# A change to a kernel

A Trainium2 kernel in raw Bass for eight cores. Each change is traced through the code before it is run; then its result is given, and at the end why.

## The inputs

From the reference program:

~~~python
D_MODEL = 1024
BATCH = 8
SEQ = 2048
DEPTH = 2
DEC_BATCH = 128
DEC_SEQ = 1
PAST_LEN = 16384
N_MIXERS = 2
N_RET_LAYERS = (DEPTH + 1) // 2
N_MLP_LAYERS = DEPTH // 2
RET_HEADS = 4
RET_DK = D_MODEL // RET_HEADS
RET_DV = 2 * RET_DK
RET_QKW = RET_HEADS * RET_DK
RET_VW = RET_HEADS * RET_DV
RET_CHUNK = 128
ROPE_BASE = 10000.0
MLP_WIDTH = 2 * D_MODEL
MLP_GROUPS = 8
MLP_GW = MLP_WIDTH // MLP_GROUPS
MLP_CHUNK = 128
ALPHA = (2 * DEPTH) ** 0.25
BETA = (8 * DEPTH) ** -0.25
LN_EPS = 1e-5
def setup_inputs(seed: int = 0) -> dict:
    key = jax.random.key(seed)
    ks = jax.random.split(key, 16)
    f32 = jnp.float32
    x_prompt = jax.random.normal(ks[0], (BATCH, SEQ, D_MODEL), f32)
    x_sample = jax.random.normal(ks[1], (DEC_BATCH, DEC_SEQ, D_MODEL), f32)
    state_ret = 0.05 * jax.random.normal(ks[2], (N_RET_LAYERS, DEC_BATCH, RET_HEADS, RET_DK, RET_DV), f32)
    ln_gain = 1.0 + 0.01 * jax.random.normal(ks[3], (DEPTH, D_MODEL), f32)
    ln_bias = 0.01 * jax.random.normal(ks[4], (DEPTH, D_MODEL), f32)
    ret_scale = jnp.concatenate([
        jnp.full((2 * RET_QKW,), D_MODEL ** -0.5, f32),
        jnp.full((RET_VW,), BETA * D_MODEL ** -0.5, f32),
        jnp.full((RET_VW,), D_MODEL ** -0.5, f32)])
    w_in_ret = jax.random.normal(ks[5], (N_RET_LAYERS, D_MODEL, 2 * RET_QKW + 2 * RET_VW), f32) * ret_scale
    gn_gain_ret = 1.0 + 0.01 * jax.random.normal(ks[6], (N_RET_LAYERS, RET_VW), f32)
    w_out_ret = BETA * RET_VW ** -0.5 * jax.random.normal(ks[7], (N_RET_LAYERS, RET_VW, D_MODEL), f32)
    mlp_scale = jnp.concatenate([
        jnp.full((MLP_WIDTH,), BETA * D_MODEL ** -0.5, f32),
        jnp.full((2 * MLP_WIDTH,), D_MODEL ** -0.5, f32)])
    w_in_mlp = jax.random.normal(ks[8], (N_MLP_LAYERS, D_MODEL, 3 * MLP_WIDTH), f32) * mlp_scale
    ln_gain_mlp = 1.0 + 0.01 * jax.random.normal(ks[9], (N_MLP_LAYERS, MLP_WIDTH), f32)
    ln_bias_mlp = 0.01 * jax.random.normal(ks[10], (N_MLP_LAYERS, MLP_WIDTH), f32)
    w_spatial = MLP_CHUNK ** -0.5 * jax.random.normal(ks[11], (N_MLP_LAYERS, MLP_GROUPS, MLP_CHUNK, MLP_CHUNK), f32)
    b_spatial = 1.0 + 0.01 * jax.random.normal(ks[12], (N_MLP_LAYERS, MLP_GROUPS, MLP_CHUNK), f32)
    w_out_mlp = BETA * MLP_WIDTH ** -0.5 * jax.random.normal(ks[13], (N_MLP_LAYERS, MLP_WIDTH, D_MODEL), f32)
    return {'x_prompt': x_prompt, 'x_sample': x_sample, 'state_ret': state_ret,
            'ln_gain': ln_gain, 'ln_bias': ln_bias,
            'w_in_ret': w_in_ret, 'gn_gain_ret': gn_gain_ret, 'w_out_ret': w_out_ret,
            'w_in_mlp': w_in_mlp, 'ln_gain_mlp': ln_gain_mlp, 'ln_bias_mlp': ln_bias_mlp,
            'w_spatial': w_spatial, 'b_spatial': b_spatial, 'w_out_mlp': w_out_mlp}
~~~

## The kernel

This version passes the check below. Parts that the changes do not touch are left out, as marked.

~~~python
import math
from contextlib import ExitStack
import numpy as np
import concourse.bass as bass
import concourse.mybir as mybir
from concourse.bass_utils import run_bass_kernel_spmd
F32 = mybir.dt.float32
BF16 = mybir.dt.bfloat16
AF = mybir.ActivationFunctionType
ALU = mybir.AluOpType
T = 2048
D = 1024
H = 4
TB = 512
NB = T // TB
NCH = TB // 128
NU = H * NB
NG = NU * NCH
NS = 16
# ... lines 20 to 23 left out
def _consts():
# ... lines 25 to 28 left out
    c['ident'] = np.eye(128, dtype=f32)
# ... lines 30 to 44 left out
    c['cs_s'] = np.ascontiguousarray(np.broadcast_to(np.cos(angs).astype(f32)[None, :], (NS, 128)))
    c['sn_s'] = np.ascontiguousarray(np.broadcast_to(np.sin(angs).astype(f32)[None, :], (NS, 128)))
# ... lines 47 to 50 left out
    c['dk16'] = (np.eye(NS, dtype=f32) / 16.0)
# ... lines 52 to 54 left out
CONST_SHAPES = {
    'ident': [128, 128], 'mask16': [128, 512], 'kdec16': [128, 4], 'crossb': [128, 512],
    'cosT': [128, T], 'sinT': [128, T], 'cs_s': [NS, 128], 'sn_s': [NS, 128], 'causal': [128, 128],
    'dmask': [128, NS * NS], 'dk16': [NS, NS],
}
IN_SHAPES = {
    'x': [T, D], 'xT': [NB, 128, 8, TB], 'xs': [NS, D], 'xsT': [128, 8, NS], 'st': [NS, H, 256, 512],
    'w1': [16, 128, 4096], 'w2': [16, 128, 4096],
    'ln_gain': [2, D], 'ln_bias': [2, D], 'gncol': [128, 16], 'glcol': [128, 16], 'blcol': [128, 16],
    'lgm': [1, 2048], 'lbm': [1, 2048], 'wsT': [128, 1024], 'bsp': [1, 1024], 'ws00': [1, 8], 'bs0': [1, 8],
# ... lines 65 to 68 left out
def build_program(gl, g1):
    nc = bass.Bass("TRN2", target_bir_lowering=False)
    di = {}
    for n, s in list(IN_SHAPES.items()) + list(CONST_SHAPES.items()):
        di[n] = nc.dram_tensor(n, s, F32, kind="ExternalInput").ap()
    do = {n: nc.dram_tensor(n, s, F32, kind="ExternalOutput").ap() for n, s in OUT_SHAPES.items()}
    gscr = nc.dram_tensor("gscr", [16, 128, 16, 128], BF16).ap()
    x1scr = nc.dram_tensor("x1scr", [16, 128, D], F32).ap()
    with ExitStack() as es:
# ... lines 78 to 82 left out
        XT = at("XT", at0, [128, NB, 8, TB], BF16)
        slab0 = at0 + 32768
        slab = [at(f"slab{i}", slab0 + i * 8192, [128, 4096], BF16) for i in range(6)]
        col = [slab[i][:].rearrange("p (i k n) -> p i k n", i=4, k=8) for i in range(6)]
        row8 = [v3(slab[i][:], 8) for i in range(6)]
        row4 = [v3(slab[i][:], 4) for i in range(6)]
        p0 = slab0 + 6 * 8192
        c0 = p0 + 28672
        identb = at("identb", c0, [128, 128], BF16)
# ... lines 92 to 125 left out
        on = [at(f"on{i}", a0 + 27136 + 2048 * i, [128, 512], F32) for i in range(2)]
# ... lines 127 to 131 left out
        csn = at("csn", b0, [NS, 256], F32)
        dk16 = at("dk16", b0 + 1024, [NS, 16], F32)
# ... lines 134 to 152 left out
        YT = at("YT", a0 + 43008, [128, 16, 1024], BF16)
# ... lines 154 to 163 left out
        wb8 = at("wb8", a0 + 94464, [NS, 16], F32)
# ... lines 165 to 170 left out
        cst_ld = sem("cst_ld")
        id_ld = sem("id_ld")
        xT_ld = [sem(f"xT_ld{b}") for b in range(NB)]
        q0_ld = [sem(f"q0_ld{i}") for i in range(4)]
        slab_ld = [sem(f"slab_ld{i}") for i in range(6)]
# ... lines 176 to 185 left out
        sc_ld = sem("sc_ld")
# ... lines 187 to 270 left out
        def slab_need(i):
            if i == 0:
                return None
            return slab_ld[i % 6], 16 * (i // 6 + (0 if i % 6 == 0 else 1))
        ugs = []
        for hf in range(2):
# ... lines 277 to 322 left out
        def tensor_program(pe):
# ... lines 324 to 334 left out
            def transposes(bk, src, n, np_, full):
                pv = v3(bankb[bk][:, 0:n * np_], n)
                for i in range(n):
                    ins = pe.transpose(pv[:, i, :], src[0:np_, i * 128:(i + 1) * 128], identb[:np_, :np_])
                ins.then_inc(full, 1)
            def proj(n, i):
# ... lines 341 to 343 left out
                if h == 0 and i == 0:
                    pe.wait_ge(xT_ld[b], 32 if b == 0 else 16)
                if b == 0 and h == 0 and i < 4:
                    pe.wait_ge(q0_ld[i], 16)
                elif b == 0 and i == 0:
                    need(slab_need(s))
                elif b == 0 and i == 4:
                    need(slab_need(s + 1))
                for k in range(8):
                    if i < 4:
                        ins = pe.matmul(pt, col[s % 6][:, i, k, :], XT[:, b, k, :], start=(k == 0), stop=(k == 7))
                    else:
                        ins = pe.matmul(pt, XT[:, b, k, (i - 4) * 128:(i - 3) * 128], row8[(s + 1) % 6][:, k, :],
                                        start=(k == 0), stop=(k == 7))
                ins.then_inc(pj_full, 1)
            def gate(g):
                h, b, c = g // 16, g // 4 % 4, g % 4
                pt = take(('sg', g), next_bank('ring', RING))
                if g % 16 == 0:
                    need(slab_need(3 * h + 2))
                for k in range(8):
                    ins = pe.matmul(pt, XT[:, b, k, c * 128:(c + 1) * 128], row8[(3 * h + 2) % 6][:, k, :], start=(k == 0), stop=(k == 7))
                ins.then_inc(sg_full, 1)
            def scores(g):
                m, c = divmod(g, 4)
                par, cs = m % 2, slice(c * 128, (c + 1) * 128)
                pt = take(('sc', g), X)
                if c == 0:
                    pe.wait_ge(rope_pool, 4 * m + 4)
                for dt in range(2):
# ... lines 374 to 379 stand in the diff
            def update(g):
                m, c = divmod(g, 4)
                p0, p1 = take(('pu', g), X), take(('pu', g), Y)
                pe.wait_ge(kd_act, g + 1)
                pe.wait_ge(vh_act, g + 1)
                pe.matmul(p0, kd[g % 2][:, 0:128], vh[m % 2][:, c, :], start=True, stop=True)
                pe.matmul(p1, kd[g % 2][:, 128:256], vh[m % 2][:, c, :], start=True, stop=True).then_inc(pu_full, 1)
            def ret_out(g):
                m, c = divmod(g, 4)
                pt = take(('po', g), PO)
                first = g % 16 == 0
                pe.wait_ge(sc_dve, g + 1)
                ins = pe.matmul(pt, scb[g % 2][:], vh[m % 2][:, c, :], start=True, stop=first)
                if not first:
                    pe.wait_ge(qs_pool, n_qs(g))
                    pe.wait_ge(sbf_act, n_sbf(g - 1))
                    for dt in range(2):
                        ins = pe.matmul(pt, qs[g % 2][:, dt, :], Sbf[(g - 1) % 2][:, dt, :], start=False, stop=(dt == 1))
                ins.then_inc(po_full, 1)
            def gated(g):
                take(('gT', g), Z)
                pe.wait_ge(gt_pool, g + 1)
                transposes(Z, gt[g % 2], 4, 128, gT_full)
            def sample_proj(i, w, src):
                pt = take(('sp', i), next_bank('ring', RING))
                for k in range(8):
                    ins = pe.matmul(pt[0:NS, :], XTs[:, k, :], w(k), start=(k == 0), stop=(k == 7))
# ... lines 407 to 437 left out
                pe.wait_ge(sgt_pool, h + 1)
                transposes(Z, gts[:, h * 512:(h + 1) * 512], 4, NS, strn_full)
            def out_proj(k, nh, banks):
                tc = k % 16
                pt = take(('o', k, nh), next_bank('ring', banks))
                if k < 16:
                    if nh == 0:
                        pe.wait_ge(gi_ld[k % 3], 16 * (k // 3 + 1))
                    src, cs, s = gTi[k % 3], slice(0, 128), 12
                else:
                    src, cs, s = YT, slice(tc % 8 * 128, tc % 8 * 128 + 128), 28 + 16 * (tc // 8)
                for t in range(16):
                    if k % 8 == 0 and nh == 0 and t % 4 == 0 and k != 8:
                        need(slab_need(s + t // 4))
                    if k >= 16 and k % 8 == 0 and nh == 0:
                        hf = k // 8 - 2
                        pe.wait_ge(yt_pool, ugq[(hf, t // 4, t % 4, 1)] + 1)
                    ins = pe.matmul(pt, src[:, t, cs], row4[(s + t // 4) % 6][:, t % 4, nh * 512:(nh + 1) * 512],
                                    start=(t == 0), stop=(t == 15))
                ins.then_inc(o_full, 1)
            def flush(tc):
                take(('fl', tc), Z)
                pe.wait_ge(xb_act, tc + 1)
                transposes(Z, xb[tc % 2], 8, 128, fl_full)
            def sample_out(i, src, s, banks):
                pt = take(('sy', i), next_bank('ring', banks))
                for t in range(16):
# ... lines 465 to 471 stand in the diff
                    if g >= 0:
                        scores(g)
                        gate(g)
                        update(g)
                    if n < NU:
                        proj(n, order(n)[2 * c])
                    else:
                        out_proj(c, 0, RING)
                    if g >= 0:
                        outer(g)
# ... lines 482 to 490 stand in the diff
                    if n == NU and c > 0:
                        flush(c - 1)
                    if n < NU:
                        proj(n, order(n)[2 * c + 1])
                    else:
                        out_proj(c, 1, RING)
                    if g > 0:
                        gated(g - 1)
            for tc in range(4, 16):
                if tc == 4:
                    read_out(NG - 1)
                if tc == 6:
                    sample_gated(3)
                if tc == 8:
                    pe.wait_ge(strn_dve, strn_no[('g', 3)] + 1)
                    for i in range(2):
                        sample_out(i, gTs, 12, RING + (PO,))
                if tc == 11:
                    take(('strn', 'x', 0), Z)
                    pe.wait_ge(sxb_act, 1)
                    transposes(Z, xsb, 8, NS, strn_full)
                if tc == 12:
                    pe.wait_ge(ones_pool, 1)
                    pe.wait_ge(set_dve, 1)
                    for i in range(2):
                        pt = take(('set', i), (X, Y)[i])
                        pe.matmul(pt, onesb[:], wsTb[:, i * 4:(i + 1) * 4, :].rearrange("p a b -> p (a b)"),
# ... lines 518 to 523 left out
            for hf in range(2):
                for s in range(4):
                    sl = 16 + 16 * hf + s
                    need(slab_need(sl))
                    for j in range(8):
# ... lines 529 to 534 left out
                        for k in range(8):
                            ins = pe.matmul(pt, XT[:, tc // 4, k, tc % 4 * 128:tc % 4 * 128 + 128], row8[sl % 6][:, k, :],
# ... lines 537 to 553 left out
                for u in ugs:
# ... lines 555 to 558 left out
                    for kind, sl, full in (('u', su, u_full), ('g', sgl, g_full)):
                        pt = take((kind,) + u, next_bank('ug', (0, 1, 2, 3)))
                        if t == 0 and bl == 0:
                            need(slab_need(sl))
                        for k in range(8):
                            if t < 4:
                                ins = pe.matmul(pt, col[sl % 6][:, t, k, :], XT[:, 2 * hf + bl, k, :], start=(k == 0), stop=(k == 7))
                            else:
                                ins = pe.matmul(pt[0:NS, :], XTs[:, k, :], col[sl % 6][:, :, k, :], start=(k == 0), stop=(k == 7))
                        ins.then_inc(full, 1)
                    if late is not None:
                        mix(late)
                    late = u if t < 4 else None
                    if t == 3 and bl == 1 and fg > 0 and hf == 1:
                        take(('strn', 'y', fg - 1), Z)
                        pe.wait_ge(yt_pool, ugq[(1, fg - 1, 4, 0)] + 1)
                        transposes(Z, ysb[:, (fg - 1) * 512:fg * 512], 4, NS, strn_full)
                if late is not None:
                    mix(late)
                for j in range(8):
                    k = 16 + 8 * hf + j
                    if hf == 1 and j == 1:
                        take(('strn', 'y', 3), Z)
                        pe.wait_ge(yt_pool, len(ugs))
                        transposes(Z, ysb[:, 1536:2048], 4, NS, strn_full)
                    if hf == 1 and j == 2:
                        pe.wait_ge(strn_dve, strn_no[('y', 3)] + 1)
                        for i in range(2, 4):
                            sample_out(i, yTs, 44, (0, 1, 2, 3))
# ... lines 588 to 596 stand in the diff
            def gate(g):
                act.wait_ge(sg_full, g + 1)
                if g >= 3:
                    act.wait_ge(gt_pool, g - 2)
                act.activation(sg[g % 3][:], bank[home[('sg', g)]], AF.Silu).then_inc(sg_act, 1)
            def state(g):
                if g % 16 == 15:
                    return
                act.wait_ge(s_dve, g + 1)
                if g >= 2:
                    act.wait_ge(po_full, g)
                act.activation(Sbf[g % 2][:], S32[g // 16][:], AF.Copy).then_inc(sbf_act, 1)
            def values(n, i):
                act.wait_ge(pj_full, n_pj(n, i))
                if n >= 2:
                    act.wait_ge(po_full, 4 * (n - 1))
                act.activation(vh[n % 2][:, i - 4, :], bank[home[('pj', n, i)]], AF.Copy).then_inc(vh_act, 1)
            def sample_state(w):
                h, u = divmod(w, NS)
                act.wait_ge(ss_dve, w + 1)
                act.dma_start(out=do['ss'][u, h].rearrange("(dt p) e -> p dt e", p=128), in_=stu[w % 4][:]).then_inc(st_st[w % 4], 16)
                if w >= 2:
                    act.wait_ge(spos_full, w - 1)
                act.activation(s1b[w % 2][:], stu[w % 4][:], AF.Copy).then_inc(s1_act, 1)
            def normal(g):
                act.wait_ge(rstd_pool, g + 1)
                if g >= 2:
                    act.wait_ge(gt_pool, g - 1)
                act.activation(on[g % 2][:], bank[PO], AF.Identity, scale=mvt[g % 4][:, 2:3], bias=mvt[g % 4][:, 3:4]).then_inc(on_act, 1)
            def sample_in(h):
                for k in range(3):
                    i = 3 * h + k
                    act.wait_ge(sp_full, i + 1)
                    src = bank[home[('sp', i)]][0:NS, :]
                    if k == 0:
                        if h > 0:
                            act.wait_ge(qkb_dve, h)
                        act.activation(sqk[:], src, AF.Copy).then_inc(sp_act, 1)
                    elif k == 1:
                        if h >= 2:
                            act.wait_ge(su_full, NS * (h - 1))
                        act.activation(vsb[h % 2][:], src, AF.Copy).then_inc(sp_act, 1)
                    else:
                        if h >= 2:
                            act.wait_ge(sgt_pool, h - 1)
                        act.activation(ssg[h % 2][:], src, AF.Silu).then_inc(sp_act, 1)
            def sample_normal(h):
                act.wait_ge(srstd_pool, h + 1)
                if h > 0:
                    act.wait_ge(sgt_pool, h)
                act.activation(son[:], bank[SPOS][0:NS, :], AF.Identity, scale=smvt[:, 2:3], bias=smvt[:, 3:4]).then_inc(son_act, 1)
            def x1_bf16(k):
                act.wait_ge(ln_dve, k + 1)
                if k >= 2:
                    act.wait_ge(fl_full, k - 1)
                act.activation(xb[k % 2][:], R[k % 4][:], AF.Copy).then_inc(xb_act, 1)
            def x1_T(tc):
                act.wait_ge(fl_full, tc + 1)
                b, c = divmod(tc, 4)
                act.activation(XT[:, b, :, c * 128:(c + 1) * 128], v3(bankb[Z], 8), AF.Copy).then_inc(fl_act, 1)
            for n in range(NU + 1):
                for c in range(NCH):
                    g = 4 * (n - 1) + c
                    ia, ib = order(min(n, NU - 1))[2 * c:2 * c + 2]
                    if g >= 0:
                        keys(g)
                        if g > 0:
                            normal(g - 1)
                        gate(g)
                        state(g)
                    if n % 4 == 1 and n > 4 and c == 1:
                        sample_normal(n // 4 - 1)
                    if n < NU and ia >= 4:
# ... lines 670 to 676 stand in the diff
                    if n == NU and c > 0:
                        x1_bf16(c - 1)
                        x1_T(c - 1)
            normal(NG - 1)
            for tc in range(4, 16):
                x1_bf16(tc - 1)
                if tc == 5:
                    sample_normal(3)
                if tc == 10:
                    act.wait_ge(sln_dve, 1)
                    act.activation(xsb[:], Rs[:], AF.Copy).then_inc(sxb_act, 1)
                x1_T(tc - 1)
            x1_bf16(15)
            for hf in range(2):
                for s in range(4):
                    for j in range(8):
                        if hf == 0 and s == 0 and j == 2:
                            x1_T(15)
                        i = 32 * hf + 8 * s + j
                        act.wait_ge(v_full, i + 1)
                        if 8 * s + j >= 3:
                            act.wait_ge(gv_dve, i - 2)
                        elif hf == 1:
                            act.wait_ge(yt_pool, 32)
                        act.activation(gelu[i % 3][:], bank[home[('v', hf, s, j)]], AF.Gelu).then_inc(gv_act, 1)
                    if hf == 1:
                        act.wait_ge(sp_full, 13 + s)
# ... lines 704 to 706 left out
                        act.activation(gvs[:, s * 512:(s + 1) * 512], bank[home[('sp', 12 + s)]][0:NS, :], AF.Gelu).then_inc(sp_act, 1)
                for u in ugs:
                    if u[0] != hf:
                        continue
                    q = ugq[u]
                    np_ = 128 if u[2] < 4 else NS
                    act.wait_ge(u_full, q + 1)
                    if u[1:] == (0, 0, 0):
                        act.wait_ge(gv_dve, 32 * (hf + 1))
                    if q >= 3:
                        act.wait_ge(yt_pool, q - 2)
                    act.activation(gelu[q % 3][:np_, :], bank[home[('u',) + u]][:np_, :], AF.Gelu).then_inc(gu_act, 1)
                    act.wait_ge(g_full, q + 1)
                    if q >= 2:
                        act.wait_ge(p_dve, q - 1)
                    act.activation(tanh[q % 2][:np_, :], bank[home[('g',) + u]][:np_, :], AF.Tanh, scale=0.5).then_inc(th_act, 1)
            for i in range(4):
                act.wait_ge(st_st[i], 16 * NG // 4)
        def vector_program(dve):
            seq = [0]
            def step(ins):
                ins.then_inc(dve_seq, 1)
                seq[0] += 1
                return seq[0]
            def stats(srcs, outs):
                for o, s in zip(outs, srcs):
                    last = step(dve.bn_stats(o, s))
# ... lines 734 to 739 stand in the diff
            def state(g):
                dve.wait_ge(pu_full, g + 1)
                h = g // 16
                s = S32[h][:].rearrange("p a b -> p (a b)")
                if g % 16 == 0:
                    if h == 3:
                        dve.wait_ge(sp_st, 16)
                    dve.tensor_copy(s, pair).then_inc(s_dve, 1)
                else:
                    dve.wait_ge(sbf_act, n_sbf(g - 1))
                    dve.scalar_tensor_tensor(s, s, gl[h], pair, ALU.mult, ALU.add).then_inc(s_dve, 1)
            def rope(n, i):
                p = bank[home[('pj', n, i)]]
                j = 2 * n + i // 2
                dve.wait_ge(pj_full, n_pj(n, i))
                if i == 0:
                    dve.wait_ge(cs_ld[n % 2], 32 * (n // 2 + 1))
                for kk, tab in ((0, cosb), (1, sinb)) if i % 2 == 0 else ((2, sinb), (3, cosb)):
                    x = 4 * j + kk
                    if x >= 6:
                        jo, ko = divmod(x - 6, 4)
                        dve.wait_ge(rope_pool, 2 * jo + (1 if ko in (0, 2) else 2))
                    ins = dve.tensor_tensor(ropet[x % 6][:], p, tab[n % 2][:], ALU.mult)
                ins.then_inc(rope_dve, 1)
            def ret_stats(g):
                dve.wait_ge(po_full, g + 1)
                if g >= 4:
# ... lines 767 to 782 left out
            cs2 = csn[:, 0:128].unsqueeze(1).to_broadcast([NS, 2, 128])
            sn2 = csn[:, 128:256].unsqueeze(1).to_broadcast([NS, 2, 128])
            def sample_rope(h):
                dve.wait_ge(sp_act, 3 * h + 1)
                dve.wait_ge(dve_seq, seq[0])
                if h == 0:
                    dve.wait_ge(sc_ld, 80)
# ... lines 790 to 834 left out
                last = step(dve.bn_stats(lstt[k % 4][:, nh, :], r))
                if nh == 1:
                    dve.wait_ge(dve_seq, last)
                    dve.bn_aggr(lmvt[k % 4][:, 0:2], lstt[k % 4][:]).then_inc(lmv_dve, 1)
            def layer_norm(r, mv, gain, bias, mv_ready, rstd_ready, done):
                dve.wait_ge(mv_ready[0], mv_ready[1])
                m = step(dve.scalar_tensor_tensor(r, r, mv[:, 0:1], gain, ALU.subtract, ALU.mult))
                dve.wait_ge(dve_seq, m)
                dve.wait_ge(rstd_ready[0], rstd_ready[1])
                dve.scalar_tensor_tensor(r, r, mv[:, 2:3], bias, ALU.mult, ALU.add).then_inc(done, 1)
            def normal(k):
                if k == 0:
                    dve.wait_ge(lnb_ld, 32)
                elif k == 16:
                    dve.wait_ge(lnb_ld, 64)
                layer_norm(R[k % 4][:], lmvt[k % 4][:], lnb[:, 0, :], lnb[:, 1, :], (lmv_dve, k + 1), (lrstd_pool, k + 1), ln_dve)
            def sample_residual(li):
                for nh in range(2):
                    i = 2 * li + nh
                    r = Rs[:, nh * 512:(nh + 1) * 512]
                    dve.wait_ge(sy_full, i + 1)
                    if li == 0:
                        dve.wait_ge(xs_ld, 16)
                    else:
                        dve.wait_ge(sxb_act, 1)
                    dve.scalar_tensor_tensor(r, r, ALPHA, bank[home[('sy', i)]][0:NS, :], ALU.mult, ALU.add).then_inc(sy_dve, 1)
                dve.wait_ge(sy_dve, 2 * li + 2)
                stats([Rs[:, 0:512], Rs[:, 512:1024]], [sstt[:, 0, :], sstt[:, 1, :]])
# ... lines 863 to 869 stand in the diff
                    ia, ib = order(min(n, NU - 1))[2 * c:2 * c + 2]
                    if g >= 0:
                        masked(g)
                        state(g)
                    if n == NU and c > 0:
                        normal(c - 1)
                    if g > 1:
                        gated(g - 2)
                    if n == NU:
                        residual(c, 0)
                    if g >= 0:
                        sample_state(g)
                        ret_stats(g)
                    if n % 4 == 1 and n > 4 and c == 0:
# ... lines 884 to 892 stand in the diff
                        rope(n, ib)
                    elif n == NU:
                        residual(c, 1)
            normal(3)
            gated(NG - 2)
            for tc in range(4, 16):
                if tc == 6:
                    sample_gated(3)
                if tc == 8:
                    sample_residual(0)
                if tc == 11:
                    dve.wait_ge(strn_full, strn_no[('x', 0)] + 1)
                    dve.tensor_copy(XTs[:], v3(bankb[Z][:, 0:8 * NS], 8)).then_inc(strn_dve, 1)
                    dve.wait_ge(set_ld, 48)
                    dve.wait_ge(po_full, NG)
                    dve.tensor_tensor(wsTb[:], wsTf[:], causal[:].unsqueeze(1).to_broadcast([128, 8, 128]), ALU.mult).then_inc(set_dve, 1)
                    m = step(dve.tensor_scalar(bsb[:], bsb[:], 0.5, None, ALU.mult))
                    m = step(dve.tensor_scalar(glcol[:], glcol[:], 0.5, None, ALU.mult))
                    m = step(dve.tensor_scalar(blcol[:], blcol[:], 0.5, None, ALU.mult))
                if tc == 13:
                    dve.wait_ge(dve_seq, m)
                    dve.wait_ge(sp_st, 16 * H)
                    for i in range(2):
                        dve.wait_ge(set_full, i + 1)
                        for gi in range(4 * i, 4 * i + 4):
                            for ft in (2 * gi, 2 * gi + 1):
                                dve.scalar_tensor_tensor(cbT[:, ft, :], bank[(X, Y)[i]][:, gi % 4 * 128:(gi % 4 + 1) * 128], blcol[:, ft:ft + 1],
                                                         bsb[:, gi, :], ALU.mult, ALU.add).then_inc(set_dve, 1)
# ... lines 921 to 926 left out
            for hf in range(2):
# ... lines 928 to 954 left out
                def finish(u):
# ... lines 956 to 968 left out
                    else:
                        if u[1] == 0:
                            dve.wait_ge(mv_st, 16)
                            g3 = gvs[:].rearrange("p (a b) -> p a b", a=8)
                            a = step(dve.tensor_tensor(g3, g3, wb8[:, 0:8].unsqueeze(2).to_broadcast([NS, 8, 256]), ALU.mult))
                            dve.wait_ge(dve_seq, a)
                            a = step(dve.tensor_tensor(g3, g3, wb8[:, 8:16].unsqueeze(2).to_broadcast([NS, 8, 256]), ALU.add))
# ... lines 976 to 998 left out
                for j in range(8):
                    k = 16 + 8 * hf + j
                    if hf == 1 and j == 1:
                        no = strn_no[('y', 3)]
                        dve.wait_ge(strn_full, no + 1)
                        dve.tensor_copy(yTs[:, 12:16, :], v3(bankb[Z][:, 0:4 * NS], 4)).then_inc(strn_dve, 1)
                    if hf == 1 and j == 2:
                        sample_residual(1)
                    for nh in range(2):
                        residual(k, nh)
                    normal(k)
        def gpsimd_program(pool):
            seq = [0]
            def step(ins):
                ins.then_inc(pool_seq, 1)
                seq[0] += 1
                pool.wait_ge(pool_seq, seq[0])
            def rstd(mv, np_, done, neg):
                step(pool.tensor_scalar(mv[:np_, 2:3], mv[:np_, 1:2], EPS, None, ALU.add))
                ins = pool.tensor_tensor(mv[:np_, 2:3], mv[:np_, 2:3], mhalf[:np_, :], ALU.pow)
                if neg:
                    step(ins)
                    ins = pool.tensor_scalar(mv[:np_, 3:4], mv[:np_, 0:1], mv[:np_, 2:3], -1.0, ALU.mult, ALU.mult)
                ins.then_inc(done, 1)
            def load_slab(i):
                if i >= 48:
                    return
                if i >= 6:
# ... lines 1027 to 1037 stand in the diff
                dst = (qT if i == 0 else kT)[par]
                pool.wait_ge(rope_dve, 4 * n + 2 * i + 2)
                if n >= 2:
                    pool.wait_ge(po_full, 4 * (n - 1))
                pool.tensor_tensor(dst[:, 0, :], ropet[x % 6][:], ropet[(x + 2) % 6][:], ALU.subtract).then_inc(rope_pool, 1)
                pool.tensor_tensor(dst[:, 1, :], ropet[(x + 3) % 6][:], ropet[(x + 1) % 6][:], ALU.add).then_inc(rope_pool, 1)
            def scaled(g):
                if g % 16 == 0:
                    return
                m, c = divmod(g, 4)
                h = g // 16
                pool.wait_ge(rope_pool, 4 * m + 2)
                if g >= 2:
                    pool.wait_ge(po_full, g - 1)
                pool.tensor_tensor(qs[g % 2][:], qT[m % 2][:, :, c * 128:(c + 1) * 128],
                                   cross[:, h, :].unsqueeze(1).to_broadcast([128, 2, 128]), ALU.mult).then_inc(qs_pool, 1)
            def sample_key(w):
                h, u = divmod(w, NS)
                pool.wait_ge(qkb_dve, h + 1)
                if w >= 2:
                    pool.wait_ge(su_full, w - 1)
                pool.tensor_scalar(kmb[w % 2][:], qkb[h % 2][:, 256:512], dk16[:, u:u + 1], 1.0, ALU.mult, ALU.mult).then_inc(km_pool, 1)
            def gated(g):
                pool.wait_ge(on_act, g + 1)
                pool.wait_ge(sg_act, g + 1)
                if g >= 2:
                    pool.wait_ge(gT_full, g - 1)
                pool.tensor_tensor(gt[g % 2][:], on[g % 2][:], sg[g % 3][:], ALU.mult).then_inc(gt_pool, 1)
            def sample_gated(h):
# ... lines 1067 to 1093 stand in the diff
                        load_slab(3 * (n // 4 + 1) + 1)
                    if c == 1 and n % 4 == 1 and n > 1:
                        load_slab(3 * (n // 4 + 1) + 2)
                    if n == NU and c > 0:
                        pool.wait_ge(lmv_dve, c)
                        rstd(lmvt[c - 1], 128, lrstd_pool, False)
                    if g > 0:
                        gated(g - 1)
                    if n < NU and c > 0 and order(n)[2 * c - 1] < 4:
                        rope(n, order(n)[2 * c - 1] // 2)
                    if 0 <= g + 1 < NG:
                        scaled(g + 1)
                        sample_key(g + 1)
                    if n % 4 == 1 and n > 4 and c == 2:
                        sample_gated(n // 4 - 1)
                    if g >= 0:
                        pool.wait_ge(mv_dve, g + 1)
                        rstd(mvt[g % 4], 128, rstd_pool, True)
                    if n % 4 == 1 and n > 4 and c == 0:
                        pool.wait_ge(smv_dve, n // 4)
                        rstd(smvt, NS, srstd_pool, True)
            pool.wait_ge(lmv_dve, 4)
            rstd(lmvt[3], 128, lrstd_pool, False)
            gated(NG - 1)
            load_slab(17)
            for tc in range(4, 16):
                if tc == 5:
                    pool.wait_ge(smv_dve, 4)
# ... lines 1122 to 1128 left out
            for hf in range(2):
                s0 = 16 + 16 * hf
                for i in range(2, 9):
                    load_slab(s0 + i)
# ... lines 1133 to 1135 left out
                load_slab(s0 + 9)
# ... lines 1137 to 1147 left out
                for u in ugs:
# ... lines 1149 to 1164 left out
                    if u[2] == (4 if hf else 3) and (hf or u[3] == 1):
                        load_slab(s0 + 10 + 2 * u[1])
                        load_slab(s0 + 11 + 2 * u[1])
# ... lines 1168 to 1174 left out
        def sync_program(sp):
            def load_cs(n):
# ... lines 1177 to 1179 left out
                sp.dma_start(out=cosb[n % 2][:], in_=di['cosT'][:, t0:t0 + TB]).then_inc(cs_ld[n % 2], 16)
                sp.dma_start(out=sinb[n % 2][:], in_=di['sinT'][:, t0:t0 + TB]).then_inc(cs_ld[n % 2], 16)
            def load_state(w):
                if w >= NG:
                    return
                if w >= 4:
                    sp.wait_ge(st_st[w % 4], 16 * (w // 4))
                    sp.wait_ge(s1_act, w - 3)
                h, u = divmod(w, NS)
                sp.dma_start(out=stu[w % 4][:], in_=di['st'][u, h].rearrange("(dt p) e -> p dt e", p=128)).then_inc(st_ld[w % 4], 16)
            def store_gated(g):
                h, tc = divmod(g, 16)
                sp.wait_ge(gT_dve, g + 1)
                sp.dma_start(out=gscr[tc][:, 4 * h:4 * h + 4, :], in_=gTo[g % 4][:]).then_inc(gst[g % 4], 16)
            def load_gated(tc):
                if tc >= 16:
                    return
                if tc >= 3:
                    sp.wait_ge(o_full, 2 * (tc - 3) + 2)
                sp.wait_ge(gst[tc % 4], 16 * ((48 + tc) // 4 + 1))
                sp.dma_start(out=gTi[tc % 3][:], in_=gscr[tc]).then_inc(gi_ld[tc % 3], 16)
            def load_R(k):
                src = di['x'][k * 128:(k + 1) * 128, :] if k < 16 else x1scr[k - 16]
                if k >= 4:
                    sp.wait_ge(r_st[k % 4], 16 * (k // 4))
                if 4 <= k < 20:
                    sp.wait_ge(xb_act, k - 3)
                sp.dma_start(out=R[k % 4][:], in_=src).then_inc(r_ld[k % 4], 16)
            def store_R(k):
                dst = x1scr[k] if k < 16 else do['y'][(k - 16) * 128:(k - 15) * 128, :]
                sp.wait_ge(ln_dve, k + 1)
                sp.dma_start(out=dst, in_=R[k % 4][:]).then_inc(r_st[k % 4], 16)
# ... lines 1212 to 1229 stand in the diff
            for n in range(1, NU + 1):
                for c in range(NCH):
                    g = 4 * (n - 1) + c
                    if n == NU and c == 0:
                        sp.wait_ge(po_full, 4 * (NU - 1))
                        sp.wait_ge(rope_dve, 4 * NU)
                        for k in range(4):
                            load_R(k)
                        sp.wait_ge(rope_pool, 4 * NU)
                        load_ln(0)
                    load_state(g + 3)
                    if g > 1:
                        store_gated(g - 2)
                    if g % 16 == 15:
                        sp.wait_ge(s_dve, g + 1)
                        sp.dma_start(out=do['sp'][g // 16].rearrange("(dt p) e -> p dt e", p=128), in_=S32[g // 16][:]).then_inc(sp_st, 16)
                    if c == 2 and n + 1 < NU:
                        load_cs(n + 1)
                    if n == NU - 1 and c == 0:
                        for tc in range(3):
                            load_gated(tc)
                    if n == NU and c > 0:
                        store_R(c - 1)
                        load_gated(c + 2)
            for tc in range(4, 16):
                load_R(tc)
                if tc == 4:
# ... lines 1257 to 1259 left out
                    sp.dma_start(out=wsTf[:], in_=v3(di['wsT'], 8)).then_inc(set_ld, 16)
                    sp.dma_start(out=bsb[:], in_=v3(di['bsp'][0, :].partition_broadcast(128), 8)).then_inc(set_ld, 16)
                    sp.wait_ge(gt_pool, NG)
                    sp.dma_start(out=causal[:], in_=di['causal']).then_inc(set_ld, 16)
                if tc == 7:
                    sp.wait_ge(sgt_pool, 4)
                    sp.dma_start(out=Rs[:], in_=di['xs']).then_inc(xs_ld, 16)
# ... lines 1267 to 1272 left out
            for hf in range(2):
                if hf == 1:
                    sp.wait_ge(r_st[0], 16 * 6)
                    sp.wait_ge(r_st[1], 16 * 6)
                    for i in range(2):
                        if i == 1:
                            sp.wait_ge(gvs_pool, 2)
                        sp.dma_start(out=lgb[:], in_=di['lgm'][0, i * 1024:(i + 1) * 1024].partition_broadcast(NS)).then_inc(lg_ld[i], 16)
                        sp.dma_start(out=lbb[:], in_=di['lbm'][0, i * 1024:(i + 1) * 1024].partition_broadcast(NS)).then_inc(lg_ld[i], 16)
# ... lines 1282 to 1335 left out
def kernel(x_prompt, x_sample, state_ret, ln_gain, ln_bias, w_in_ret, gn_gain_ret, w_out_ret,
# ... lines 1337 to 1346 left out
    shared = {
        'w1': _slabs_ret(A(w_in_ret)[0], A(w_out_ret)[0]), 'w2': _slabs_mlp(A(w_in_mlp)[0], A(w_out_mlp)[0]),
# ... lines 1349 to 1354 left out
        'ws00': A(A(w_spatial)[0][:, 0, 0].reshape(1, 8)), 'bs0': A(A(b_spatial)[0][:, 0].reshape(1, 8)),
# ... lines 1356 to 1358 left out
    for c in range(N_CORES):
        m = dict(shared)
        m['x'] = x_prompt[c]
        m['xT'] = A(x_prompt[c].reshape(NB, TB, 8, 128).transpose(0, 3, 2, 1))
# ... lines 1363 to 1375 left out
~~~

## The check

Each version is built for the chip and then run in the instruction-level simulator with its race detector on. The run must end, and the outputs must be finite and agree with the reference within bounds. A version can fail by a data race, a semaphore race, a deadlock, NaN or inf, wrong values, a read of memory that it has not written, or a refusal by the build. The simulator fills memory that was never written with NaN and refuses most reads of bytes that still belong to an earlier tile.

## Change 1, to the kernel above

~~~diff
--- before.py
+++ after.py
@@ -374,6 +374,8 @@
                     ins = pe.matmul(pt[:, 0:128], kT[par][:, dt, cs], qT[par][:, dt, cs], start=(dt == 0), stop=(dt == 1))
                 ins.then_inc(sc_full, 1)
                 take(('kT', g), Y)
+                if g == 0:
+                    pe.wait_ge(id_ld, 16)
                 for dt in range(2):
                     ins = pe.transpose(bankb[Y][:, dt * 128:(dt + 1) * 128], kT[par][:, dt, cs], identb[:])
                 ins.then_inc(kT_full, 1)
@@ -465,7 +467,6 @@
                     ins = pe.matmul(pt[0:NS, :], src[:, t, :], row4[(s + t // 4) % 6][:, t % 4, i % 2 * 512:(i % 2 + 1) * 512],
                                     start=(t == 0), stop=(t == 15))
                 ins.then_inc(sy_full, 1)
-            pe.wait_ge(id_ld, 16)
             for n in range(NU + 1):
                 for c in range(NCH):
                     g = 4 * (n - 1) + c
@@ -482,9 +483,9 @@
                         ret_out(g)
                         if g > 0:
                             read_out(g - 1)
-                    if n % 4 == 0 and n < NU and c == 2:
+                    if n % 4 == 0 and n < NU and c == (3 if n == 0 else 2):
                         sample_in(n // 4)
-                    if n % 4 == 0 and n < NU and c == 3:
+                    if (n % 4 == 0 and 0 < n < NU and c == 3) or (n == 1 and c == 0):
                         sample_q(n // 4)
                     if n % 4 == 1 and n > 4 and c == 3:
                         sample_gated(n // 4 - 1)
@@ -588,9 +589,10 @@
                     for nh in range(2):
                         out_proj(k, nh, (0, 1, 2, 3))
         def scalar_program(act):
-            act.wait_ge(cst_ld, 16 * 6)
             def keys(g):
                 act.wait_ge(kT_full, g + 1)
+                if g == 0:
+                    act.wait_ge(cst_ld, 16 * 6)
                 if g >= 2:
                     act.wait_ge(pu_full, g - 1)
                 act.activation(kd[g % 2][:], bankb[Y][:, 0:256], AF.Copy, scale=kdec[:, g // 16:g // 16 + 1]).then_inc(kd_act, 1)
@@ -670,7 +672,7 @@
                         values(n, ia)
                     if g >= 0:
                         sample_state(g)
-                    if n % 4 == 0 and n < NU and c == 2:
+                    if n % 4 == 0 and n < NU and c == (3 if n == 0 else 2):
                         sample_in(n // 4)
                     if n < NU and ib >= 4:
                         values(n, ib)
@@ -734,6 +736,8 @@
                 dve.wait_ge(dve_seq, last)
             def masked(g):
                 dve.wait_ge(sc_full, g + 1)
+                if g == 0:
+                    dve.wait_ge(cst_ld, 16 * 6)
                 if g >= 2:
                     dve.wait_ge(po_full, g - 1)
                 dve.tensor_tensor(scb[g % 2][:], bank[X][:, 0:128], mask[:, g // 16, :], ALU.mult).then_inc(sc_dve, 1)
@@ -863,7 +867,6 @@
                 no = 5 if li == 0 else 7
                 dve.bn_aggr(smvt[:, 0:2], sstt[:, 0:2, :]).then_inc(smv_dve, 1)
                 layer_norm(Rs[:], smvt[:], lnb[:NS, 0, :], lnb[:NS, 1, :], (smv_dve, no), (srstd_pool, no), sln_dve)
-            dve.wait_ge(cst_ld, 16 * 6)
             for n in range(NU + 1):
                 for c in range(NCH):
                     g = 4 * (n - 1) + c
@@ -884,9 +887,9 @@
                         sample_stats(n // 4 - 1)
                     if n % 4 == 1 and n > 4 and c == 3:
                         sample_gated(n // 4 - 1)
-                    if n % 4 == 0 and n < NU and c == 2:
+                    if n % 4 == 0 and n < NU and c == (3 if n == 0 else 2):
                         sample_rope(n // 4)
-                    if n % 4 == 0 and n < NU and c == 3:
+                    if (n % 4 == 0 and 0 < n < NU and c == 3) or (n == 1 and c == 0):
                         sample_q(n // 4)
                     if n < NU and ia < 4:
                         rope(n, ia)
@@ -1027,11 +1030,10 @@
                     s, n = slab_free(i - 6)
                     pool.wait_ge(s, n)
                 src = di['w1'][i] if i < 16 else di['w2'][(i - 16) % 16]
-                if i == 0:
-                    for t in range(4):
-                        pool.dma_start(out=slab[0][:, t * 1024:(t + 1) * 1024], in_=src[:, t * 1024:(t + 1) * 1024]).then_inc(q0_ld[t], 16)
-                else:
-                    pool.dma_start(out=slab[i % 6][:], in_=src).then_inc(slab_ld[i % 6], 16)
+                pool.dma_start(out=slab[i % 6][:], in_=src).then_inc(slab_ld[i % 6], 16)
+            def load_q0(t):
+                cols = slice(t * 1024, (t + 1) * 1024)
+                pool.dma_start(out=slab[0][:, cols], in_=di['w1'][0][:, cols]).then_inc(q0_ld[t], 16)
             def rope(n, i):
                 par, j = n % 2, 2 * n + i
                 x = 4 * j
@@ -1067,27 +1069,28 @@
                 pool.wait_ge(son_act, h + 1)
                 pool.wait_ge(sp_act, 3 * h + 3)
                 pool.tensor_tensor(gts[:, h * 512:(h + 1) * 512], son[:], ssg[h % 2][:], ALU.mult).then_inc(sgt_pool, 1)
+            load_q0(0)
             for hf in range(2):
                 pool.dma_start(out=XT[:, 0, 4 * hf:4 * hf + 4, :], in_=di['xT'][0][:, 4 * hf:4 * hf + 4, :]).then_inc(xT_ld[0], 16)
-                if hf == 0:
-                    load_slab(0)
-            pool.dma_start(out=identb[:], in_=di['ident']).then_inc(id_ld, 16)
+            for t in range(1, 4):
+                load_q0(t)
             load_slab(1)
             pool.dma_start(out=XTs[:], in_=di['xsT']).then_inc(xsT_ld, 16)
             load_slab(2)
-            pool.dma_start(out=XT[:, 1, :, :], in_=di['xT'][1]).then_inc(xT_ld[1], 16)
+            pool.dma_start(out=identb[:], in_=di['ident']).then_inc(id_ld, 16)
             pool.dma_start(out=dmk[:], in_=v3(di['dmask'], NS)).then_inc(dm_ld, 16)
-            for b in range(2, 4):
+            for b in range(1, 4):
                 pool.dma_start(out=XT[:, b, :, :], in_=di['xT'][b]).then_inc(xT_ld[b], 16)
             for i in range(3, 6):
                 load_slab(i)
             step(pool.memset(mhalf[:], -0.5))
             pool.memset(onesb[:], 1.0).then_inc(ones_pool, 1)
-            pool.wait_ge(cst_ld, 16 * 6)
-            pool.wait_ge(sc_ld, 80)
             for n in range(NU + 1):
                 for c in range(NCH):
                     g = 4 * (n - 1) + c
+                    if n == 0 and c == 3:
+                        pool.wait_ge(cst_ld, 16 * 6)
+                        pool.wait_ge(sc_ld, 80)
                     if c == 3 and n % 4 == 3:
                         load_slab(3 * (n // 4 + 2))
                     if c == 1 and n % 4 == 0 and n > 0:
@@ -1212,18 +1215,22 @@
             def load_ln(li):
                 for i, nm in enumerate(('ln_gain', 'ln_bias')):
                     sp.dma_start(out=lnb[:, i, :], in_=di[nm][li, :].partition_broadcast(128)).then_inc(lnb_ld, 16)
+            sp.wait_ge(xT_ld[0], 16)
             load_cs(0)
+            sp.dma_start(out=csn[:, 0:128], in_=di['cs_s']).then_inc(sc_ld, 16)
+            sp.dma_start(out=csn[:, 128:256], in_=di['sn_s']).then_inc(sc_ld, 16)
+            sp.dma_start(out=dk16[:], in_=di['dk16']).then_inc(sc_ld, 16)
+            sp.dma_start(out=wb8[:, 0:8], in_=di['ws00'][0, :].partition_broadcast(NS)).then_inc(sc_ld, 16)
+            sp.dma_start(out=wb8[:, 8:16], in_=di['bs0'][0, :].partition_broadcast(NS)).then_inc(sc_ld, 16)
+            sp.wait_ge(xT_ld[0], 32)
+            sp.wait_ge(q0_ld[3], 16)
             sp.dma_start(out=mask[:], in_=v3(di['mask16'], 4)).then_inc(cst_ld, 16)
             sp.dma_start(out=kdec[:], in_=di['kdec16']).then_inc(cst_ld, 16)
             sp.dma_start(out=cross[:], in_=v3(di['crossb'], 4)).then_inc(cst_ld, 16)
             sp.dma_start(out=gncol[:], in_=di['gncol']).then_inc(cst_ld, 16)
             sp.dma_start(out=glcol[:], in_=di['glcol']).then_inc(cst_ld, 16)
             sp.dma_start(out=blcol[:], in_=di['blcol']).then_inc(cst_ld, 16)
-            sp.dma_start(out=csn[:, 0:128], in_=di['cs_s']).then_inc(sc_ld, 16)
-            sp.dma_start(out=csn[:, 128:256], in_=di['sn_s']).then_inc(sc_ld, 16)
-            sp.dma_start(out=dk16[:], in_=di['dk16']).then_inc(sc_ld, 16)
-            sp.dma_start(out=wb8[:, 0:8], in_=di['ws00'][0, :].partition_broadcast(NS)).then_inc(sc_ld, 16)
-            sp.dma_start(out=wb8[:, 8:16], in_=di['bs0'][0, :].partition_broadcast(NS)).then_inc(sc_ld, 16)
+            sp.wait_ge(slab_ld[1], 16)
             load_cs(1)
             for w in range(3):
                 load_state(w)
~~~

### Trace

1. Hunks in order.
 - PE `scores`: the `id_ld` wait moves from before the loop to g == 0, ahead of the first `identb` transpose into bank Y.
 - PE loop: the first sample projection moves from (n=0, c=2) to (0, 3), and `sample_q(0)` from (0, 3) to (1, 0).
 - ACT: the `cst_ld` wait of 96 moves into `keys(0)`, and `sample_in(0)` moves to (0, 3).
 - DVE: the `cst_ld` wait moves into `masked(0)`, with the same moves for `sample_rope(0)` and `sample_q(0)`.
 - Pool: `load_slab` loses its special case for slab 0, `load_q0(t)` is new, the DMAs are reordered, and the waits on `cst_ld` and `sc_ld` move to (0, 3).
 - SP: new waits on `xT_ld[0]` (16, then 32), `q0_ld[3]` and `slab_ld[1]`. The `csn`, `dk16` and `wb8` loads now precede the `cst_ld` group.

2. Is `identb` read before its wait? At n = 0, g runs from -4 to -1, so `scores`, `update` and `gated` do not run. The only other transposes this early are those of `sample_q(0)`, now at (1, 0). There PE runs `scores(0)` first, which carries `pe.wait_ge(id_ld, 16)`. Closed by PE's program order.

3. Does every reader of the six `cst_ld` tables still wait? `kdec` is first read by ACT in `keys(0)`, after the wait. `mask` is first read by DVE in `masked(0)`, after the wait. `gncol`, `glcol` and `blcol` belong to later DVE work. `cross` is read by Pool in `scaled(g)`, which returns for g = 0 and first reads at g = 1, after the wait at (0, 3). The count is six DMAs of 16, or 96. Closed.

4. Does every reader of the `sc_ld` group wait? Five DMAs give 80. DVE keeps `dve.wait_ge(sc_ld, 80)` in `sample_rope(0)`. Pool first reads `dk16` in `sample_key(0)`, called at n=0, c=3, where g + 1 = 0, and that iteration begins with the 80 wait. Closed. Both earlier Pool iterations that could run `rope` read only `ropet`, written by DVE and counted by `rope_dve`.

5. Slab 0: `load_q0(0..3)` writes columns 0:1024 up to 3072:4096 of `slab[0]` from `di['w1'][0]`, with one semaphore each. `load_slab(0)` is no longer called, so `slab_ld[0]` gets its first 16 from slab 6. `slab_need(6)` gives 16*(1+0) = 16, which agrees. `proj` waits `q0_ld[i]` for i < 4 at b = 0, h = 0. The later sample projection stands behind at least as many projections as before. Closed.

6. Can the new SP waits lock up? Pool issues `load_q0(0)`, both `XT[:, 0]` halves, three more quarters, slab 1 and the rest without any wait on SP before its loop. SP's waits on `xT_ld[0]`, `q0_ld[3]` and `slab_ld[1]` therefore need only those DMAs. Pool's `cst_ld` wait at (0, 3) needs SP past `q0_ld[3]`, which is already served. DVE's `rope(0, 0)` needs `load_cs(0)`, behind one `XT` half. No cycle.

7. Does the moved sample chain lock up at (0, 3)? PE runs `proj(order[6])`, `sample_in(0)`, then `proj(order[7])`. ACT runs any `values(ia)` before `sample_in(0)` and `values(ib)` after it. DVE runs `sample_rope(0)`, which needs `sp_act` 1. If `order[6]` were a rope item, DVE would take it after `sample_rope(0)`; a small ring could make the third sample matmul wait on that bank, but `sample_rope` needs only the first sample output. Pool serves rope pairs ending at order positions 1, 3 and 5 only, so positions 6 and 7 are values anyway. The bank sequence in `take` is left out, but it is taken by call order on PE, the same order as ACT's and DVE's consumption.

8. Pool at (0, 3): `rope` of `order[5]`, if below 4, precedes `sample_key(0)`. The latter waits `qkb_dve` 1, whose increment is in left-out lines. If `sample_rope` makes it, DVE reaches it at (0, 3), before anything that needs Pool's key. If `sample_q` made it, DVE at (1, 0) would first stand in `sample_state(0)`, needing the outer product and the key: a cycle. The name holds q and k together, `kmb` reads columns 256:512 of `qkb`, and `qkb` is the natural output of rotating both; PE's query transposes need it too, before DVE's `sample_q` can copy them. So the increment comes with `sample_rope`, and the cycle does not form on this reading.

9. At (1, 0) PE runs `scores(0)`, `gate(0)`, `update(0)`, a projection, `outer(0)`, `ret_out(0)`, `sample_q(0)`, a projection. DVE runs `masked(0)`, `state(0)`, `sample_state(0)`, `ret_stats(0)`, `sample_q(0)`, then ropes: the same order. The query's consumer `read_out(0)` runs at c = 1. The Z bank is next taken by `gated(0)` at c = 1, so the sample transposes remain first there. For n = 4, 8 and 12 the conditions stay c = 2 and c = 3, and (n == 1, c == 0) gives h = 0 once. The `strn` order is unchanged. Closed.

10. `dmk` has its own `dm_ld`. Its wait is in left-out lines, and the later `sample_q(0)` keeps whatever wait it carries. `XTs` moves little and has `xsT_ld`.

11. Is `sp.wait_ge(xT_ld[0], 16)` a race? Two Pool DMAs each add 16 to `xT_ld[0]`, and nothing orders the second against this wait. The Trainium skill says two DMAs in flight on one semaphore can fill an intermediate count between them, so 16 does not prove that the first half landed. SP reads none of `XT` after it: the wait only paces `load_cs(0)`, while PE's reader waits 32. No data depends on it; what remains is whether the detector objects to the wait itself.

12. The unchanged code holds a comparison: `dve.wait_ge(sp_st, 16)` at g = 48. Stores at g = 15, 31 and 47 all add 16 to `sp_st` from one issuing queue, and the printed SP loop has no wait between them. The third follows `s_dve` 48, so it is unordered with that wait. That version passes, with data resting on the count. The new wait has the same form, from one issuing queue, with less resting on it. This does not prove acceptance for Pool's queue, so the point stays the main risk.

13. `sp.wait_ge(slab_ld[1], 16)`: can slab 7's increment, on the same semaphore, come before it? Slab 7 reuses slab 1's space through `slab_free(1)`, which needs head 0's later blocks. Block 1 needs `load_cs(1)`, issued after this wait. Ordered and closed. `xT_ld[0]` 32 and `q0_ld[3]` 16 are full totals.

14. Weighing: table reads, slab counts and the moved sample work close. The riskiest new access is the intermediate `xT_ld[0]` wait; a semaphore race there is the leading alternative, with a hang through left-out sample lines far behind. Since `XT`'s reader is guarded by `pe.wait_ge(xT_ld[b], 32 if b == 0 else 16)`, and a like wait stands in the passing version, the forecast is a pass with moderate confidence.

Verdict before the run: it passes the check (chance of passing: 62 in 100).

### Result

The version failed with a semaphore race.

~~~text
SemaphoreRace: SP (I-14427) waits for semaphore $102 xT_ld0 >= 16, which can be met by Pool (I-12731) (incremented it to 16) and also by Pool (I-12732) (incremented it to 32): on hardware the wait may pass after either.
~~~

## Trying a fix

Step 11 already found this fault. SP (I-14427) is the new `sp.wait_ge(xT_ld[0], 16)`; Pool's I-12731 and I-12732 are the two `XT[:, 0]` half loads, giving 16 and 32. The pacing wait needs a semaphore with one increment; `q0_ld[0]`, issued just before them, has that.

~~~diff
--- before.py
+++ after.py
@@ -1216,5 +1216,5 @@
                 for i, nm in enumerate(('ln_gain', 'ln_bias')):
                     sp.dma_start(out=lnb[:, i, :], in_=di[nm][li, :].partition_broadcast(128)).then_inc(lnb_ld, 16)
-            sp.wait_ge(xT_ld[0], 16)
+            sp.wait_ge(q0_ld[0], 16)
             load_cs(0)
             sp.dma_start(out=csn[:, 0:128], in_=di['cs_s']).then_inc(sc_ld, 16)
~~~

The printed code adds to `q0_ld[0]` once, in `load_q0(0)`, so 16 is its full total. Pool issues that load first and waits on nothing, hence no new cycle. `xT_ld[0]` is then awaited only at 32. For `slab_ld[1]`, slab 7 follows PE's use of slab 1. The remaining risk is the moved sample chain, whose `qkb_dve` increment is left out and could hide a deadlock. Chance of passing: 84 in 100.

The patched version passed the check.

The run confirms that the race is gone and that no second fault, such as the feared deadlock, lay behind it; the patched version was not run on a chip. The patch cures the fault. The try says that the pacing wait needs a semaphore with one increment, which is stricter than the rule: a wait for a full total is safe too, as the kept `sp.wait_ge(xT_ld[0], 32)` shows. The patch gives up one piece of the intended pacing: `load_cs(0)` and the loads behind it now follow the first quarter of `slab[0]`, and may start before either half of `XT[:, 0]` has landed. The forecast's risk in `qkb_dve` rested on left-out lines.

## Why change 1 failed

An increment that a wait did not count, but that can meet it in place of those counted, is safe only when it is ordered after the wait or after the increments counted; this rule for semaphores decides the case. The Trainium skill's DMA page adds that two DMAs in flight can mix their increments in one count. Before the change, the printed wait on this semaphore was PE's, for the full 32. On a chip only pacing was at stake: SP reads no `XT`, and the tables' readers have their own waits.

The trace in hindsight. Step 11 found the exact pair: "nothing orders the second against this wait". It then moved to whether data depends on the count, which excuses a chip and not a check that judges the wait itself. The check's own list names a semaphore race apart from a data race, so a wait can fail with no data behind it.

Step 12 lowered the doubt by analogy with `dve.wait_ge(sp_st, 16)`. It rightly kept the point as the main risk, but step 14 let that acceptance carry over to the forecast. Step 12 also says that the printed SP loop has no wait between the three stores, which is false: each store stands behind its own `sp.wait_ge(s_dve, g + 1)`, and `load_state` waits on `st_st` and `s1_act` in between. Those stores are spread over g = 15, 31 and 47, while the two `xT_ld[0]` DMAs are issued with no wait between them. The printed lines do not show why the checker accepts the `sp_st` wait, so it was no evidence for the new one. The patched version still has it and passes.

Step 14 then weighed `XT`'s reader, which was never in question. Step 8 inferred the place of the `qkb_dve` increment from buffer names; the patched version keeps that order and completes in the simulator, which rules out the feared hang there.

To carry over. When a change adds a wait on a DMA semaphore, list every increment of it that may be in flight: a wait for less than the total of unordered DMAs can be refused as a semaphore race, even if it only paces an engine and guards no data.
